# A change to a kernel

A Trainium2 kernel in raw Bass. Each change is traced through the code before it is run; then its result is given, and at the end why.

## The inputs

From the reference program:

~~~python
D_MODEL = 1024
BATCH = 1
SEQ = 512
DEPTH = 2
MEM_LEN = 256
D_FF = 2816
FFN_RES = 0.5
EPS = 1e-6
MIX_W = D_MODEL
CONV_W = D_MODEL // 4
CONV_LEN = 3
HG_HEAD_DIM = 64
HG_W = 3 * D_MODEL // 8
HG_HEADS = HG_W // HG_HEAD_DIM
HG_EXP_CLIP = 80.0
RW_HEAD_DIM = 64
RW_W = MIX_W - CONV_W - HG_W
RW_HEADS = RW_W // RW_HEAD_DIM
RW_DECAY_RANK = 64
RW_A_RANK = 64
RW_G_RANK = 128
RW_PROJ = 3 * RW_W + RW_DECAY_RANK + RW_A_RANK + RW_G_RANK
RW_SPLITS = (RW_W, 2 * RW_W, 3 * RW_W, 3 * RW_W + RW_DECAY_RANK, 3 * RW_W + RW_DECAY_RANK + RW_A_RANK)
RW_DECAY_SCALE = 0.606531
RW_GN_EPS = 64e-5
CONV_PROJ = 3 * CONV_W
HG_PROJ = 4 * HG_W
IN_W = CONV_PROJ + HG_PROJ + RW_PROJ
CHUNK = 64
XA_HEADS = 4
XA_HEAD_DIM = D_MODEL // XA_HEADS
DEPTH_2 = 1
A_HEADS = 4
A_QK_DIM = 64
A_V_DIM = 2 * A_QK_DIM
B_HEADS = 4
B_HEAD_DIM = 64
DILATED_PATTERNS = ((128, 1), (512, 4), (2048, 16))
DILATED_BLK = 128
C_HEADS = 4
C_HEAD_DIM = 64
IDX_HEADS = 8
IDX_DIM = 64
TOPK_MAX = 256
def setup_inputs(seed=0):
    out = dict(first_inputs(seed))
    for name, value in second_inputs(seed + 1).items():
        if name != "x":
            out[name + "_2"] = value
    return out
def setup_inputs(seed=0):
    import zlib
    import numpy as np
    out = dict(_drawn_inputs(seed))
    spreads = {}
    factors = {'conv_b': 3.071,
     'hgrn_lb_logits': 6.726,
     'hgrn_norm': 4.168,
     'rwkv_k_k': 6.96,
     'rwkv_ln_w': 4.694,
     'xattn_norm': 8.0,
     'mem_norm': 7.561,
     'ffn2_norm': 3.686,
     'lam_q1_2': 5.905,
     'lam_k1_2': 5.002,
     'norm_mem_2': 5.256,
     'norm_memkv_2': 3.691,
     'conv_b_2': 11.724,
     'lam_q2_2': 3.824,
     'lam_k2_2': 3.001}
    for name, (base, spread) in spreads.items():
        noise = np.random.default_rng([zlib.crc32(name.encode()), seed]).standard_normal(out[name].shape)
        drawn = base * np.exp(spread * noise) if base else spread * noise
        out[name] = jnp.asarray(drawn.astype(out[name].dtype))
    for name, factor in factors.items():
        out[name] = (out[name] * factor).astype(out[name].dtype)
    return out
~~~

## The kernel

This version passes the check below. Parts that the changes do not touch are left out, as marked.

~~~python
from contextlib import ExitStack, contextmanager
import math
import numpy as np
import concourse.bass as bass
from concourse import mybir
F32 = mybir.dt.float32
F32R = mybir.dt.float32r
I32 = mybir.dt.int32
ALU = mybir.AluOpType
ACT = mybir.ActivationFunctionType
AX = mybir.AxisListType
P = 128
D = 1024
S = 512
# ... lines 15 to 17 left out
KD = D // P
KF = DFF // P
C = 64
NCH = S // C
# ... lines 22 to 85 left out
def stage(nc, *signals):
    with ExitStack() as held:
        sems = [held.enter_context(nc.semaphore(name)) for name in signals]
        with nc.Block(no_gpsimd_drain=True) as block:
            yield (block, *sems)
        first, last = min(s.num for s in sems), max(s.num for s in sems)
        nc.all_engine_barrier(sems_to_clear=range(first, last + 1))
def chain(engine, sem):
    count = [0]
    def link(instruction):
        instruction.then_inc(sem, 1)
        count[0] += 1
        engine.wait_ge(sem, count[0])
    return link
def flat(unit):
    return unit.rearrange("p a t -> p (a t)")
# ... lines 102 to 106 left out
class Core:
    def __init__(self, nc, held):
        self.nc = nc
        at = (nc.sbuf_base + 31) // 32 * 32
# ... lines 111 to 125 left out
        self.gate = sb("gate", [P, 7, S], at + 2 * HALF * kb2)
# ... lines 127 to 147 left out
        self.ps = held.enter_context(nc.psum_tensor("ps", [P, 8, 512], F32))
# ... lines 149 to 153 left out
        last = max(s.num for s in self.loaded)
# ... lines 155 to 157 left out
    def c(self, name):
        return self.const[:, CONST[name][0]:CONST[name][0] + CONST[name][1]]
    def v1(self, name, k):
        return self.vec1[:, VEC1[name][0] + k:VEC1[name][0] + k + 1]
    def v2(self, name, k):
        return self.vec2[:, VEC2[name][0] + k:VEC2[name][0] + k + 1]
    def eps(self, n=0):
        return self.small[:, 126 + n:127 + n]
# ... lines 166 to 189 left out
        self.core, self.w, self.then = core, w, then
        self.halved, self.parted, self.used = halved, parted, used
        self.base = [n - core.ahead * 16 for n in core.n_loaded]
        self.loaded_ahead = core.ahead
        full, rest = divmod(w.n_slots, SLOTS)
        core.n_loaded = [self.base[j] + 16 * (full + (j < rest)) + (16 if then else 0) for j in range(SLOTS)]
        core.ahead = 1 if then else 0
    def sync(self, sp):
        core, w = self.core, self.w
# ... lines 199 to 216 left out
        core, width = self.core, self.w.width
# ... lines 218 to 222 left out
        core, width = self.core, self.w.width
# ... lines 224 to 227 left out
        core = self.core
# ... lines 229 to 263 left out
        self.core, self.gain = core, gain
        self.root = core.tail[:, 4 * S:5 * S]
    def begin(self, rooted, inverted, whole, upper, ready):
        self.rooted, self.inverted, self.whole, self.upper, self.ready = rooted, inverted, whole, upper, ready
    def scalar(self, act):
        core = self.core
# ... lines 270 to 274 left out
        core = self.core
# ... lines 276 to 293 left out
        self.core = core
# ... lines 295 to 305 left out
def linear(core, w, k_tiles, finish, source=None, then=None, rhs=None, on="scalar", n_tok=S, sums=False):
# ... lines 307 to 315 left out
        def _(sp):
            stream.sync(sp)
# ... lines 318 to 342 left out
        def _(act):
            def square(i, j):
                act.wait_ge(out_done, i * SLOTS + (j + 1))
                act.activation(core.tail[:, j * S:(j + 1) * S],
                               core.resid[:, bass.ds(i * SLOTS + j, 1), :].rearrange("p a t -> p (a t)"),
                               ACT.Square).then_inc(squared, 1)
            mine = take(act) if on == "scalar" else square if sums else lambda i, j: None
            split = lambda i, j, first: stream.split_hi(act, i, j, first)
            with_source(act, w.n_slots, split, mine, source.scalar if source is not None else None)
        @block.vector
        def _(dve):
            split = lambda i, j, first: stream.split_lo(dve, i, j, first)
            mine = take(dve) if on == "vector" else lambda i, j: None
            with_source(dve, w.n_slots, split, mine, source.vector if source is not None else None)
# ... lines 357 to 362 left out
def into(dst, first=0):
# ... lines 364 to 372 left out
def natural_linear(core, w, x, tok_tiles, dst, then=None):
# ... lines 374 to 376 left out
    with stage(nc, "halved", "parted", "used", "copied") as (block, halved, parted, used, copied):
        stream = Stream(core, w, then, halved, parted, used)
        @block.sync
        def _(sp):
            stream.sync(sp)
# ... lines 382 to 396 left out
        def _(act):
# ... lines 398 to 401 left out
            for g in range(groups):
                act.wait_ge(used, SLOTS * (g + 1))
                for t in range(tok_tiles):
                    src = core.ps[:, 3 * g + t, :] if tok_tiles <= 3 else core.ps[:, (4 * g + t) % 8, :]
                    act.activation(dst[:, t, g * 512:(g + 1) * 512], src, ACT.Copy).then_inc(copied, 1)
        @block.vector
        def _(dve):
            for g in range(groups):
                for j in range(SLOTS):
                    stream.split_lo(dve, g, j, g == 0)
def rms_norm(core, src, gain, n_tok=S, dst=None, parts=None):
    nc = core.nc
    sq = flat(core.scr[:, :, :])
    root = sq[:, KD * n_tok:(KD + 1) * n_tok]
    whole = sq[:, 0:KD * n_tok].rearrange("p (k t) -> p k t", k=KD)
    with stage(nc, "squared", "summed", "rooted", "inverted", "scaled", "upper", "lower") as (
            block, squared, summed, rooted, inverted, scaled, upper, lower):
        @block.scalar
        def _(act):
            for k in range(KD):
                act.activation(sq[:, k * n_tok:(k + 1) * n_tok], src(k), ACT.Square).then_inc(squared, 1)
            act.wait_ge(summed, 1)
            act.activation(root, core.ps[:, 0, 0:n_tok], ACT.Sqrt, bias=core.eps(), scale=1.0 / D).then_inc(rooted, 1)
            if parts:
                for k in range(KD):
                    act.wait_ge(scaled, k + 1)
                    act.activation(parts[0][:, k, :], whole[:, k, :], ACT.Copy).then_inc(upper, 1)
        @block.tensor
        def _(pe):
            for k in range(KD):
                pe.wait_ge(squared, k + 1)
                last = pe.matmul(core.ps[:, 0, 0:n_tok], core.c("ones"), sq[:, k * n_tok:(k + 1) * n_tok],
                                 start=(k == 0), stop=(k == KD - 1))
            last.then_inc(summed, 1)
        @block.vector
        def _(dve):
# ... lines 438 to 440 left out
            for k in range(KD):
                to = whole[:, k, :] if parts else dst(k)
# ... lines 443 to 448 left out
def sum_squares(core):
    sq = flat(core.scr[:, :, :])
    with stage(core.nc, "squared") as (block, squared):
        @block.scalar
        def _(act):
            for k in range(KD):
                act.activation(sq[:, k * S:(k + 1) * S], core.resid[:, k, :], ACT.Square).then_inc(squared, 1)
        @block.tensor
        def _(pe):
            for k in range(KD):
                pe.wait_ge(squared, k + 1)
                pe.matmul(core.ps[:, 7, :], core.c("ones"), sq[:, k * S:(k + 1) * S], start=(k == 0),
                          stop=(k == KD - 1))
# ... lines 462 to 467 left out
def gated_in(core, w, source=None, then=None):
    nc = core.nc
    gate, whole = core.gate[:, 0:2, :], core.gate[:, 2:4, :]
# ... lines 471 to 477 left out
        def _(sp):
            stream.sync(sp)
        @block.tensor
        def _(pe):
            stream.multiply(pe, KD, x_parts(core), S,
                            lambda i, j: pe.wait_ge(whole_done, i * 2 + (j // 2 + 1 - 2)), ready)
        @block.scalar
        def _(act):
            def take(i, j):
                if j % 2:
                    return
                act.wait_ge(used, i * SLOTS + (j + 1))
                act.activation(gate[:, j // 2, :], core.ps[:, j, :], ACT.Silu).then_inc(gate_done, 1)
            with_source(act, w.n_slots, lambda i, j, first: stream.split_hi(act, i, j, first), take,
                        source.scalar if source is not None else None)
# ... lines 493 to 508 left out
def swiglu(core, w_in, w_out, layer, gain, scale, then, gate=gated_in):
# ... lines 510 to 519 left out
    ps = core.ps
# ... lines 521 to 611 left out
    linear(core, o, KD, onto(core, 1.0), Mixed(core), then, on="vector", sums=True)
# ... lines 613 to 630 left out
    ps = core.ps
# ... lines 632 to 634 left out
        def _(pe):
            for n, (src, _) in enumerate(moves):
                for q in range(4):
                    if n >= 2:
                        pe.wait_ge(copied_v if n % 2 else copied_a, 4 * (n // 2 - 1) + q + 1)
                    for m in range(3):
                        last = pe.transpose(ps[:, 4 * (n % 2) + q, m * P:(m + 1) * P], src(m, q),
                                            core.c("ident"))
                    last.then_inc(turned, 1)
        @block.scalar
        def _(act):
            for n in range(0, n_moves, 2):
                for q in range(4):
                    act.wait_ge(turned, 4 * n + q + 1)
                    act.activation(moves[n][1][:, q, :], ps[:, q, 0:384], ACT.Copy).then_inc(copied_a, 1)
        @block.vector
        def _(dve):
            for n in range(1, n_moves, 2):
                for q in range(4):
                    dve.wait_ge(turned, 4 * n + q + 1)
                    dve.tensor_copy(moves[n][1][:, q, :], ps[:, 4 + q, 0:384]).then_inc(copied_v, 1)
def half(h):
    return slice(C * h, C * h + C)
SYSTEMS = [(m, h, c) for m in range(3) for h in range(2) for c in range(NCH)]
def by_head(ps, base, m, h, c, n=1):
# ... lines 660 to 662 left out
def hgrn(core, layer):
    nc, ps, big = core.nc, core.ps, core.big
    u = [core.scr[:, n, :] for n in range(9)]
    three = lambda a: a.rearrange("p (m t) -> p m t", m=3)
    q, k, v, g = (big[:, n:n + 3, :] for n in (HQ, HF, HI, HG))
    b, gates_e, t2, t3 = u[0], u[1], u[2], u[3]
    qe, ke = u[4], u[5]
    v_n, ke_n = (u[n].rearrange("p (q f) -> p q f", q=4) for n in (6, 7))
    att = u[8]
# ... lines 672 to 674 left out
    with stage(nc, "step_v", "step_a", "clipped", "exp_done", "soft", "ranged", "ln_done", "f_used", "kgate", "cum",
# ... lines 676 to 710 left out
        def _(act):
# ... lines 712 to 716 left out
            act.activation(qe, qe, ACT.Ln, bias=core.c("ones")[:, 0:1]).then_inc(soft, 1)
# ... lines 718 to 720 left out
            act.activation(f, f, ACT.Sigmoid, scale=-1.0).then_inc(kgate, 1)
# ... lines 722 to 726 left out
            act.activation(qe, b, ACT.Exp).then_inc(grown, 1)
    to_token_major(core, [(tokens_of(v), v_n), (tokens_of(three(ke)), ke_n)])
    gap, pair = [u[1], u[5]], [u[2], u[3]]
    with stage(nc, "step", "gapped", "grown", "formed", "scored", "picked") as (
            block, step, gapped, grown, formed, scored, picked):
        @block.vector
        def _(dve):
            link = chain(dve, step)
            link(dve.memset(att, 0.0))
# ... lines 736 to 743 left out
            def form(n):
# ... lines 745 to 748 left out
                for side, x in ((1, q), (0, k)):
                    dve.tensor_tensor(cut(pair[n % 2])[:, :, side], cut(gap[n % 2])[:, :, side],
                                      cut(flat(x))[:, :, side], ALU.mult).then_inc(formed, 1)
            def pick(n):
# ... lines 753 to 756 left out
                for half_banks in range(4):
                    bank = 4 * (n % 2) + half_banks
                    dve.copy_predicated(
                        att[:, half_banks * 384:(half_banks + 1) * 384].rearrange("p (n t) -> p n t", t=C),
                        mask.bitcast(I32).unsqueeze(1).to_broadcast([P, 6, C]),
                        ps[:, bank, 0:384].rearrange("p (n t) -> p n t", t=C)).then_inc(picked, 1)
# ... lines 763 to 771 left out
        def _(act):
            for n in range(len(LEVELS)):
                act.wait_ge(gapped, 2 * (n + 1))
                act.activation(gap[n % 2], gap[n % 2], ACT.Exp).then_inc(grown, 1)
        @block.tensor
        def _(pe):
            for n in range(len(LEVELS) + 1):
                if n:
                    pe.wait_ge(formed, 2 * n)
                if n >= 2:
                    pe.wait_ge(picked, 4 * (n - 1))
                for m, h, c in SYSTEMS:
                    cols = slice(c * C, (c + 1) * C)
                    src = three(pair[(n - 1) % 2])[half(h), m, cols]
                    last = pe.matmul(by_head(ps, 4 * (n % 2), m, h, c), k[half(h), m, cols] if n == 0 else src,
                                     q[half(h), m, cols] if n == 0 else src, start=True, stop=True)
                last.then_inc(scored, 1)
# ... lines 789 to 817 stand in the diff
                link(dve.tensor_tensor(s3(state[:, c + 1, :]), s3(state[:, c, :]),
                                       dv[:, :, c:c + 1].to_broadcast([P, 3, C]), ALU.mult))
                link(dve.tensor_tensor(state[:, c + 1, :], state[:, c + 1, :], kv[:, c, :], ALU.add))
# ... lines 821 to 868 stand in the diff
            for h in range(2):
                for c in range(r, NCH, 2):
                    q = c // 2
                    at = slice((2 * m + h) * C, (2 * m + h + 1) * C)
                    last = pe.matmul(ps[half(h), 2 * r + q // 2, q % 2 * 192 + m * C:q % 2 * 192 + (m + 1) * C],
                                     left[half(r), q, at], right[half(r), q, at], start=True, stop=True)
    last.then_inc(done, 1)
def take_updates(act, ps, kv, taken):
    dst = kv.rearrange("p (b q r) f -> p b q r f", b=2, r=2)
    for bank in range(4):
# ... lines 879 to 889 stand in the diff
    r = c % 2
    n = (h * 4 + c // 2) * 3 + m
    return ps[half(r), base + 3 * r + n // 8, n % 8 * C:(n % 8 + 1) * C]
def parity_banks(ps, r):
    return ps[half(r), 3 * r:3 * r + 3, :].rearrange("p b t -> p (b t)")
def rwkv(core, w2a2, g2, layer):
    nc, ps, big = core.nc, core.ps, core.big
    s = [core.scr[:, n, :] for n in range(9)]
    a = [flat(big[:, 3 * n:3 * n + 3, :]) for n in range(9)]
    spare = core.spare
    three = lambda x: x.rearrange("p (m t) -> p m t", m=3)
    r, k, v = a[6], a[7], a[8]
    mixed = core.scr[:, :, :].rearrange("p a t -> p (a t)")[:, 0:11 * S].rearrange("p (m t) -> p m t", m=11)
    p11 = big[:, RR:RG + 1, :]
    lora_w = s[8][:, 0:768].rearrange("p (n c) -> p n c", n=2)
    log_w, gate_a, cum_w, kk = s[4], s[5], s[6], s[7]
    g, bonus = a[0], a[1]
    ar = flat(big[:, 6:12, :]).rearrange("p (w m c t) -> p w m c t", w=2, m=3, c=NCH)
# ... lines 908 to 910 left out
    chunks = lambda x: x.rearrange("p (m c t) -> p m c t", m=3, c=NCH)
    with stage(nc, "lora", "step", "mixed", "squashed", "low_rank", "opened", "lora_g") as (
            block, lora, step, mixed_done, squashed, low_rank, opened, lora_g):
        @block.sync
        def _(sp):
            sp.dma_start(lora_w[:, 0, :], w2a2[bass.ds(layer, 1)].rearrange("a p c -> (a p) c")).then_inc(lora, 16)
            sp.dma_start(lora_w[:, 1, :], g2[bass.ds(layer, 1)].rearrange("a p c -> (a p) c")).then_inc(lora_g, 16)
        @block.vector
        def _(dve):
            link = chain(dve, step)
            link(dve.tensor_tensor(mixed[:, :, 1:S], p11[:, :, 0:S - 1], p11[:, :, 1:S], ALU.subtract))
            link(dve.tensor_scalar(mixed[:, :, 0:1], p11[:, :, 0:1], -1.0, None, ALU.mult))
            for m in reversed(range(11)):
                dve.scalar_tensor_tensor(p11[:, m, :], mixed[:, m, :], core.v1("mu", m), p11[:, m, :], ALU.mult,
                                         ALU.add).then_inc(mixed_done, 1)
# ... lines 926 to 928 left out
            for m in range(3):
                link(dve.tensor_tensor_scan(three(cum_w)[:, m], core.c("runs"), three(log_w)[:, m], 0.0, ALU.mult,
                                            ALU.add))
        @block.scalar
        def _(act):
# ... lines 934 to 937 left out
            for m in range(3):
                act.wait_ge(low_rank, m + 1)
                act.activation(three(log_w)[:, m], ps[:, m, :], ACT.Sigmoid, bias=core.v1("w0", m)).then_inc(opened, 1)
            for m in range(3):
                act.wait_ge(low_rank, m + 4)
                act.activation(three(gate_a)[:, m], ps[:, 3 + m, :], ACT.Sigmoid, bias=core.v1("a0", m)).then_inc(opened, 1)
            for m in range(3):
                act.wait_ge(low_rank, m + 7)
                act.activation(three(g)[:, m], ps[:, (6 + m) % 8, :], ACT.Copy).then_inc(opened, 1)
# ... lines 947 to 962 left out
    with stage(nc, "step", "squared", "summed", "rooted", "rated", "bonus_sum", "shifted", "grown") as (
# ... lines 964 to 966 left out
        def _(dve):
            link = chain(dve, step)
            dve.tensor_tensor(e_prev, cum_w, log_w, ALU.subtract).then_inc(shifted, 1)
# ... lines 970 to 998 left out
        def _(pe):
            pe.wait_ge(squared, 1)
            for m in range(3):
                last = pe.matmul(ps[:, m, :], core.c("pair"), three(norm)[:, m], start=True, stop=True)
            last.then_inc(summed, 1)
            pe.wait_ge(rated, 1)
            for m in range(3):
                last = pe.matmul(ps[:, 3 + m, :], core.c("pair"), three(prod)[:, m], start=True, stop=True)
            last.then_inc(bonus_sum, 1)
        @block.scalar
        def _(act):
            act.wait_ge(summed, 1)
            act.activation(three(norm), ps[:, 0:3, :], ACT.Sqrt).then_inc(rooted, 1)
            act.wait_ge(shifted, 1)
            act.activation(e_in, cum_w, ACT.Exp).then_inc(grown, 1)
            act.activation(e_out, cum_w, ACT.Exp, scale=-1.0).then_inc(grown, 1)
            act.activation(e_prev, e_prev, ACT.Exp).then_inc(grown, 1)
    v_n, k_n, b_n, a_n = (s[n].rearrange("p (q f) -> p q f", q=4) for n in range(4))
    to_token_major(core, [(tokens_of(three(v)), v_n), (tokens_of(three(k_hat)), k_n),
                          (tokens_of(three(b_hat)), b_n), (tokens_of(three(a_flat)), a_n)])
    n_t, ka, rb, rk, inv = s[4], s[5], s[6], s[7], s[8]
    inv_t, x, n_level = a[4], a[5], a[7]
# ... lines 1021 to 1023 left out
    with stage(nc, "made", "masked", "inverse", "step") as (block, made, masked, inverse, step):
        hv = lambda buf, h: place(buf)[:, 4 * h:4 * h + 4]
        @block.tensor
        def _(pe):
# ... lines 1028 to 1036 left out
            for h in range(2):
# ... lines 1038 to 1042 left out
                last.then_inc(made, 1)
        @block.vector
        def _(dve):
            link = chain(dve, step)
            for n, (from_a, from_r) in enumerate(((n_t, rb), (ka, rk))):
                for h in range(2):
                    dve.wait_ge(made, 2 * n + h + 1)
                    dve.tensor_tensor(hv(from_a, h), wide(0)[:, 4 * h:4 * h + 4], many(core.c("before"), 4, 3),
                                      ALU.mult).then_inc(masked, 1)
                    dve.tensor_tensor(hv(from_r, h), wide(1)[:, 4 * h:4 * h + 4], many(core.c("upto"), 4, 3),
                                      ALU.mult).then_inc(masked, 1)
            for h in range(2):
                dve.wait_ge(made, 5 + h)
# ... lines 1056 to 1059 left out
            dve.tensor_tensor(place(inv_t), place(n_t), many(core.c("lev")[:, 0:C], 8), ALU.mult).then_inc(inverse, 1)
            dve.wait_ge(inverse, 2)
            inv_q = inv.rearrange("p (b n t) -> p b n t", b=4, n=6)
            dve.tensor_tensor(inv_q, inv_q, many(core.c("eye"), 4), ALU.add).then_inc(step, 1)
            dve.wait_ge(inverse, 3)
            dve.tensor_tensor(place(inv_t), place(inv_t), many(core.c("eye"), 8), ALU.add).then_inc(step, 1)
            dve.wait_ge(step, 2)
    n_merge = len(LEVELS) - 1
    with stage(nc, "cut", "made_x", "took_x", "made_t", "took_t", "made_tt", "took_tt") as (
            block, cut_n, made_x, took_x, made_t, took_t, made_tt, took_tt):
        def products(pe, r, lhs, rhs, done):
            for m in range(3):
                for h in range(2):
                    for c in range(r, NCH, 2):
                        last = pe.matmul(by_parity(ps, 0, m, h, c), att_of(lhs, m, h, c), att_of(rhs, m, h, c),
                                         start=True, stop=True)
            last.then_inc(done, 1)
        @block.tensor
        def _(pe):
            for n in range(n_merge):
# ... lines 1080 to 1084 left out
                if n < n_merge - 1:
                    for r in range(2):
                        pe.wait_ge(took_x, 2 * n + r + 1)
                        products(pe, r, inv_t, x, made_t)
                for r in range(2):
# ... lines 1090 to 1093 left out
                    products(pe, r, x, inv_t, made_tt)
        @block.scalar
        def _(act):
            for n in range(n_merge):
                for r in range(2):
                    act.wait_ge(made_x, 2 * n + r + 1)
                    act.activation(x[half(r), :], parity_banks(ps, r), ACT.Copy).then_inc(took_x, 1)
        @block.vector
        def _(dve):
# ... lines 1103 to 1106 left out
            for n in range(n_merge):
                if n < n_merge - 1:
                    dve.wait_ge(made_x, 2 * (n + 1))
                    cut(n + 1)
                    for r in range(2):
                        dve.wait_ge(made_t, 2 * n + r + 1)
                        dve.tensor_tensor(inv[half(r), :], inv[half(r), :], parity_banks(ps, r),
                                          ALU.add).then_inc(took_t, 1)
                for r in range(2):
                    dve.wait_ge(made_tt, 2 * n + r + 1)
                    dve.tensor_tensor(inv_t[half(r), :], inv_t[half(r), :], parity_banks(ps, r),
                                      ALU.add).then_inc(took_tt, 1)
    q1, from_v = a[6], a[7]
    from_state = spare[:, 0:U3]
    state = spare[:, U3:U3 + 9 * 192].rearrange("p (c f) -> p c f", c=9)
    kv = a[8].rearrange("p (c f) -> p c f", c=NCH)
    u_all, y = s[8], a[5]
    head = lambda m, h: slice((2 * m + h) * C, (2 * m + h + 1) * C)
# ... lines 1125 to 1156 stand in the diff
        def _(pe):
            for c in range(NCH):
                pe.wait_ge(s_done, c + 1)
                for h in range(2):
                    for m in range(3):
                        last = pe.matmul(ps[half(c % 2), h, m * C:(m + 1) * C],
# ... lines 1163 to 1237 stand in the diff
QT = S // P
def block2_small(core, lam_in, idx_in):
    nc = core.nc
    lam = core.small[:, 56:64]
    w = core.scr[:, 7, 0:KD * 72].rearrange("p (k n) -> p k n", k=KD)
    x = core.spare[:, 0:KD * S].rearrange("p (k t) -> p k t", k=KD)
    with stage(nc, "lam_in", "idx_in", "step", "prod", "summed", "exped", "keyed", "weighed", "taken", "joined") as (
            block, lam_there, idx_there, step, prod, summed, exped, keyed, weighed, taken, joined):
        @block.sync
        def _(sp):
            sp.dma_start(lam[0:64, 0:4], lam_in).then_inc(lam_there, 16)
            sp.dma_start(core.scr[:, 7, 0:KD * 72], idx_in).then_inc(idx_there, 16)
        @block.vector
        def _(dve):
            link = chain(dve, step)
            dve.tensor_tensor(core.spare[:, 0:KD * S], flat(core.x_hi[:, :, :]).bitcast(F32),
                              flat(core.x_lo[:, :, :]).bitcast(F32), ALU.add).then_inc(joined, 1)
# ... lines 1255 to 1259 left out
            link(dve.tensor_scalar(core.small[:, 64:65], core.small[:, 64:65], -LAM_INIT, None, ALU.add))
# ... lines 1261 to 1263 left out
        def _(act):
            act.wait_ge(summed, 1)
            act.activation(lam[:, 6:8], core.ps[:, 0, 0:2], ACT.Exp).then_inc(exped, 1)
            act.wait_ge(keyed, 1)
            act.activation(core.big[:, IK, :], core.ps[:, 1, :], ACT.Copy).then_inc(taken, 1)
        @block.tensor
        def _(pe):
            pe.wait_ge(prod, 1)
            pe.matmul(core.ps[:, 0, 0:2], core.c("ones")[0:64, :], lam[0:64, 4:6], start=True, stop=True).then_inc(summed, 1)
# ... lines 1273 to 1284 left out
def select_keys_and_bias(core, rel_bias, reach_rows, reach_flags, skewed):
    nc, ps = core.nc, core.ps
    bias = core.scr[:, 0:4, :].rearrange("p a t -> p (a t)").rearrange("p (h k) -> p h k", h=HEADS)
# ... lines 1288 to 1295 left out
    with stage(nc, "scored", "clipped", "added", "step", "maxed0", "maxed1", "maxed2", "out0", "out1", "out2",
               "rows_in", "table_in", "flags_in", "made", "copied", "kept", "shifted") as (
# ... lines 1298 to 1300 left out
        def _(sp):
# ... lines 1302 to 1304 left out
            sp.wait_ge(copied, HEADS)
# ... lines 1306 to 1308 left out
            sp.dma_start(bias, bass.AP(tensor=skewed.tensor, offset=P - 1,
                                       ap=[[row - 1, P], [REACH, HEADS], [1, S]])).then_inc(shifted, 16)
            sp.wait_ge(shifted, 16)
# ... lines 1312 to 1330 left out
        def _(act):
            for n in range(n_parts):
# ... lines 1333 to 1336 left out
                act.activation(part[:, n % 2, 0:(i + 1) * P], ps[:, n % 4, 0:(i + 1) * P], ACT.Relu,
                               scale=64 ** -0.5).then_inc(clipped, 1)
# ... lines 1339 to 1344 left out
        def _(dve):
# ... lines 1346 to 1360 left out
            for i in range(1, QT):
                at = work[:, i - 1, i * P:(i + 1) * P]
# ... lines 1363 to 1377 left out
def block2_attention(core):
    nc, ps, big = core.nc, core.ps, core.big
    bias = core.scr[:, 0:4, :].rearrange("p a t -> p (a t)").rearrange("p (h k) -> p h k", h=HEADS)
# ... lines 1381 to 1384 left out
    v_n = flat(big[:, VN:VN + 8, :]).rearrange("p (t f) -> p t f", t=QT)
# ... lines 1386 to 1395 left out
    with stage(nc, "scored", "biased", "topped", "exped", "inverted", "shared", "turned", "turned_out", "gathered",
# ... lines 1397 to 1400 left out
        def _(pe):
# ... lines 1402 to 1417 left out
            def gather(n):
# ... lines 1419 to 1422 left out
                at = h * P if h < 4 else (2 * A_HEADS + h - 4) * C
                to = ps[:, 6 + n % 2, 0:P] if h < 4 else ps[half(h % 2), 6 + n % 2, 0:P]
# ... lines 1425 to 1515 left out
    sq = core.scr[:, 5:9, 0:S]
    with stage(nc, "squared", "summed", "rooted", "step") as (block, squared, summed, rooted, step):
        @block.scalar
        def _(act):
            act.activation(sq, out[:, 0:4, :], ACT.Square).then_inc(squared, 1)
            act.wait_ge(summed, 1)
            act.activation(sq, ps[:, 0:4, :], ACT.Sqrt, bias=core.eps(), scale=1.0 / P).then_inc(rooted, 1)
        @block.tensor
        def _(pe):
            pe.wait_ge(squared, 1)
            for h in range(4):
                last = pe.matmul(ps[:, h, :], core.c("ones"), sq[:, h, :], start=True, stop=True)
            last.then_inc(summed, 1)
        @block.vector
        def _(dve):
            link = chain(dve, step)
            dve.wait_ge(rooted, 1)
            link(dve.reciprocal(sq, sq))
            link(dve.tensor_scalar(core.small[:, 65:66], core.v2("subln", 0), 1.0 - LAM_INIT, None, ALU.mult))
            for h in range(4):
                link(dve.scalar_tensor_tensor(out[:, h, :], out[:, h, :], core.small[:, 65:66], sq[:, h, :], ALU.mult,
                                              ALU.mult))
def conv_gated_in(core, w, source, then, half_no):
# ... lines 1539 to 1541 left out
    with stage(nc, "halved", "parted", "used", "raw_in", "tap", "conv_done", "gate_done", "whole_done", "upper_done",
# ... lines 1543 to 1552 left out
        def _(sp):
            stream.sync(sp)
        @block.tensor
        def _(pe):
            stream.multiply(pe, KD, x_parts(core), S, lambda i, j: pe.wait_ge(raw_in, i * SLOTS + (j + 1 - SLOTS)),
                            ready)
# ... lines 1559 to 1571 left out
        def _(dve):
            def take(i, j):
                n = j // 2
                dve.wait_ge(raw_in, i * SLOTS + (j + 1))
                to = conv[:, j, :]
# ... lines 1577 to 1603 left out
        core = Core(nc, held)
        core.skewed = skewed
# ... lines 1606 to 1615 left out
        finish_out(core, out, raw=until <= 14)
# ... lines 1617 to 1620 left out
        def _(sp):
            for (dst, src), sem in zip(moves, there):
                sp.dma_start(dst, src).then_inc(sem, 16)
            if ahead is not None:
                for j in range(SLOTS):
                    ahead.load(core, sp, 0, j)
            for sem in there:
                sp.wait_ge(sem, 16)
    if ahead is not None:
        core.n_loaded = [n + 16 for n in core.n_loaded]
        core.ahead = 1
# ... lines 1632 to 1661 left out
        def _(act):
            act.wait_ge(shifted, L)
            act.activation(core.small[:, 8:8 + 3 * L], core.small[:, 8:8 + 3 * L], ACT.Exp).then_inc(exped, 1)
def layer_of_block1(core, io, layer, reached):
    v1 = lambda name: lambda k: core.v1(name, k)
# ... lines 1667 to 1680 left out
    linear(core, mix_out, KD, onto(core, 1.0), Mixed(core), query, on="vector", sums=True)
# ... lines 1682 to 1718 left out
        def _(sp):
            sp.dma_start(out, core.resid[:, :, :]).then_inc(stored, 16)
            sp.wait_ge(stored, 16)
# ... lines 1722 to 1785 left out
~~~

## The check

Each version is built for the chip and then run in the instruction-level simulator with its race detector on. The run must end, and the outputs must be finite and agree with the reference within bounds. A version can fail by a data race, a semaphore race, a deadlock, NaN or inf, wrong values, a read of memory that it has not written, or a refusal by the build. The simulator fills memory that was never written with NaN and refuses most reads of bytes that still belong to an earlier tile.

## Change 1, to the kernel above

~~~diff
--- before.py
+++ after.py
@@ -789,29 +789,47 @@
     o = three(u[2])
     kv = u[3].rearrange("p (c f) -> p c f", c=NCH)
     state = core.spare[:, 0:9 * 192].rearrange("p (c f) -> p c f", c=9)
-    with stage(nc, "inside", "added", "taken", "step", "carried", "crossed", "summed_v") as (
-            block, inside, added, taken, step, carried, crossed, summed_v):
-        @block.tensor
-        def _(pe):
-            chunk_outputs(pe, ps, inside, lambda m, h, c: [
-                (v_n[half(c % 2), c // 2, (2 * m + h) * C:(2 * m + h + 1) * C], att_of(att, m, h, c))])
-            pe.wait_ge(taken, 3)
+    sq, root = three(u[0]), three(u[1])
+    with stage(nc, "inside", "added", "taken", "copied", "step", "carried", "crossed", "summed_v", "squared", "meant",
+               "rooted", "inverted", "scaled") as (
+            block, inside, added, taken, copied, step, carried, crossed, summed_v, squared, meant, rooted, inverted,
+            scaled):
+        @block.tensor
+        def _(pe):
             chunk_updates(pe, ps, added, ke_n, v_n)
-            pe.wait_ge(taken, 7)
+            for m in range(3):
+                if m == 2:
+                    pe.wait_ge(taken, 2)
+                chunk_outputs(pe, ps, inside, lambda m, h, c: [
+                    (v_n[half(c % 2), c // 2, (2 * m + h) * C:(2 * m + h + 1) * C], att_of(att, m, h, c))], 4, [m])
             pe.wait_ge(carried, 1)
-            state_outputs(pe, ps, crossed, state, lambda m, h, c: three(qe)[half(h), m, c * C:(c + 1) * C])
-        @block.scalar
-        def _(act):
-            for m in range(3):
-                act.wait_ge(inside, m + 1)
-                copy_by_parity(act, ps, m, o, taken)
+            pe.wait_ge(taken, 4)
+            for m in range(3):
+                if m:
+                    pe.wait_ge(copied, m)
+                state_outputs(pe, ps, crossed, state, lambda m, h, c: three(qe)[half(h), m, c * C:(c + 1) * C], 2, [m])
+            for m in range(3):
+                pe.wait_ge(copied, 3)
+                pe.wait_ge(squared, m + 1)
+                pe.matmul(ps[:, m, :], core.c("pair"), sq[:, m, :], start=True, stop=True).then_inc(meant, 1)
+        @block.scalar
+        def _(act):
             act.wait_ge(added, 1)
             take_updates(act, ps, kv, taken)
+            for m in range(3):
+                act.wait_ge(inside, m + 1)
+                copy_by_parity(act, ps, m, o, copied, 4)
+            for m in range(3):
+                act.wait_ge(summed_v, 2 * (m + 1))
+                act.activation(sq[:, m, :], o[:, m, :], ACT.Square).then_inc(squared, 1)
+            for m in range(3):
+                act.wait_ge(meant, m + 1)
+                act.activation(root[:, m, :], ps[:, m, :], ACT.Sqrt, bias=core.eps(), scale=1.0 / C).then_inc(rooted, 1)
         @block.vector
         def _(dve):
             link = chain(dve, step)
             link(dve.memset(state[:, 0, :], 0.0))
-            dve.wait_ge(taken, 7)
+            dve.wait_ge(taken, 4)
             dv = dec.rearrange("p (m c) -> p m c", m=3)
             for c in range(NCH):
                 s3 = lambda x: x.rearrange("p (m e) -> p m e", m=3)
@@ -821,48 +839,39 @@
             dve.engine_nop().then_inc(carried, 1)
             for m in range(3):
                 dve.wait_ge(crossed, m + 1)
+                dve.wait_ge(copied, m + 1)
                 for h in range(2):
-                    dve.tensor_tensor(o[half(h), m, :], o[half(h), m, :], ps[half(h), 2 * m + h, :],
+                    dve.tensor_tensor(o[half(h), m, :], o[half(h), m, :], ps[half(h), (2 * m + h + 2) % 8, :],
                                       ALU.add).then_inc(summed_v, 1)
             dve.wait_ge(summed_v, 6)
-    head_rms = [(o[:, m, :], core.y[:, 2 + m, :], core.v1("hgrn_norm", m), g[:, m, :]) for m in range(3)]
-    with stage(nc, "squared", "summed", "rooted", "step") as (block, squared, summed, rooted, step):
-        sq, root = three(u[0]), three(u[1])
-        @block.scalar
-        def _(act):
-            act.activation(flat(sq), flat(o), ACT.Square).then_inc(squared, 1)
-            act.wait_ge(summed, 1)
-            act.activation(root, ps[:, 0:3, :], ACT.Sqrt, bias=core.eps(), scale=1.0 / C).then_inc(rooted, 1)
-        @block.tensor
-        def _(pe):
-            pe.wait_ge(squared, 1)
-            for m in range(3):
-                last = pe.matmul(ps[:, m, :], core.c("pair"), sq[:, m, :], start=True, stop=True)
-            last.then_inc(summed, 1)
-        @block.vector
-        def _(dve):
-            link = chain(dve, step)
-            dve.wait_ge(rooted, 1)
-            link(dve.reciprocal(flat(root), flat(root)))
-            for m, (src, dst, gain, gate) in enumerate(head_rms):
-                link(dve.scalar_tensor_tensor(dst, src, gain, root[:, m, :], ALU.mult, ALU.mult))
-                link(dve.tensor_tensor(dst, dst, gate, ALU.mult))
+            for m in range(3):
+                dve.wait_ge(rooted, m + 1)
+                dve.reciprocal(root[:, m, :], root[:, m, :]).then_inc(inverted, 1)
+            for m in range(3):
+                dve.wait_ge(inverted, m + 1)
+                dve.scalar_tensor_tensor(core.y[:, 2 + m, :], o[:, m, :], core.v1("hgrn_norm", m), root[:, m, :],
+                                         ALU.mult, ALU.mult).then_inc(scaled, 1)
+            for m in range(3):
+                dve.wait_ge(scaled, m + 1)
+                dve.tensor_tensor(core.y[:, 2 + m, :], core.y[:, 2 + m, :], g[:, m, :], ALU.mult).then_inc(inverted, 1)
+            dve.wait_ge(inverted, 6)
 def att_of(att, m, h, c):
     at = ((h * 4 + c // 2) * 3 + m) * C
     return att[half(c % 2), at:at + C]
-def chunk_outputs(pe, ps, done, terms):
-    for m in range(3):
+def chunk_outputs(pe, ps, done, terms, base=0, tiles=range(3)):
+    for m in tiles:
         for r in range(2):
             for h in range(2):
                 for c in range(r, NCH, 2):
                     pairs = terms(m, h, c)
                     for n, (lhs, rhs) in enumerate(pairs):
-                        last = pe.matmul(ps[half(h), 2 * m + r, c // 2 * C:(c // 2 + 1) * C], lhs, rhs,
+                        last = pe.matmul(ps[half(h), (base + 2 * m + r) % 8, c // 2 * C:(c // 2 + 1) * C], lhs, rhs,
                                          start=(n == 0), stop=(n == len(pairs) - 1))
         last.then_inc(done, 1)
-def copy_by_parity(act, ps, m, o, taken):
+def copy_by_parity(act, ps, m, o, taken, base=0):
     dst = o[:, m, :].rearrange("p (q r t) -> p r q t", r=2, t=C)
-    act.activation(dst, ps[:, 2 * m:2 * m + 2, 0:256].rearrange("p r (q t) -> p r q t", t=C), ACT.Copy).then_inc(taken, 1)
+    bank = (base + 2 * m) % 8
+    act.activation(dst, ps[:, bank:bank + 2, 0:256].rearrange("p r (q t) -> p r q t", t=C), ACT.Copy).then_inc(taken, 1)
 def chunk_updates(pe, ps, done, left, right):
     for r in range(2):
         for m in range(3):
@@ -879,11 +888,11 @@
         r, b = divmod(bank, 2)
         act.activation(dst[:, b, :, r, :], ps[:, bank, 0:384].rearrange("p (q f) -> p q f", q=2),
                        ACT.Copy).then_inc(taken, 1)
-def state_outputs(pe, ps, done, state, q):
-    for m in range(3):
+def state_outputs(pe, ps, done, state, q, base, tiles):
+    for m in tiles:
         for h in range(2):
             for c in range(NCH):
-                last = pe.matmul(ps[half(h), 2 * m + h, c * C:(c + 1) * C], state[half(h), c, m * C:(m + 1) * C],
+                last = pe.matmul(ps[half(h), (base + 2 * m + h) % 8, c * C:(c + 1) * C], state[half(h), c, m * C:(m + 1) * C],
                                  q(m, h, c), start=True, stop=True)
         last.then_inc(done, 1)
 def by_parity(ps, base, m, h, c):
@@ -1125,32 +1134,41 @@
     with stage(nc, "made", "taken") as (block, made, taken):
         @block.tensor
         def _(pe):
-            for m, h, c in SYSTEMS:
-                last = pe.matmul(by_parity(ps, 0, m, h, c), att_of(ka, m, h, c), v_n[half(c % 2), c // 2, head(m, h)],
-                                 start=True, stop=True)
-            last.then_inc(made, 1)
-            pe.wait_ge(taken, 2)
-            for m, h, c in SYSTEMS:
-                last = pe.matmul(by_parity(ps, 0, m, h, c), att_of(inv_t, m, h, c), att_of(q1, m, h, c), start=True,
-                                 stop=True)
-            last.then_inc(made, 1)
-            pe.wait_ge(taken, 4)
-            chunk_outputs(pe, ps, made, lambda m, h, c: [
-                (a_n[half(c % 2), c // 2, head(m, h)], att_of(inv_t, m, h, c))])
+            for r in range(2):
+                for m in range(3):
+                    for h in range(2):
+                        for c in range(r, NCH, 2):
+                            last = pe.matmul(by_parity(ps, 0, m, h, c), att_of(ka, m, h, c),
+                                             v_n[half(r), c // 2, head(m, h)], start=True, stop=True)
+                last.then_inc(made, 1)
+            for r in range(2):
+                pe.wait_ge(taken, r + 1)
+                for m in range(3):
+                    for h in range(2):
+                        for c in range(r, NCH, 2):
+                            last = pe.matmul(by_parity(ps, 0, m, h, c), att_of(inv_t, m, h, c), att_of(q1, m, h, c),
+                                             start=True, stop=True)
+                last.then_inc(made, 1)
+            for m in range(3):
+                if m:
+                    pe.wait_ge(taken, 2 + m)
+                chunk_outputs(pe, ps, made, lambda m, h, c: [
+                    (a_n[half(c % 2), c // 2, head(m, h)], att_of(inv_t, m, h, c))], 6, [m])
             pe.wait_ge(taken, 7)
             chunk_updates(pe, ps, made, k_n, v_n)
         @block.scalar
         def _(act):
             for n, dst in enumerate((q1, from_v)):
-                act.wait_ge(made, n + 1)
-                for p in range(2):
-                    act.activation(dst[half(p), :], parity_banks(ps, p), ACT.Copy).then_inc(taken, 1)
-            for m in range(3):
-                act.wait_ge(made, 3 + m)
-                copy_by_parity(act, ps, m, three(from_state), taken)
-            act.wait_ge(made, 6)
+                for r in range(2):
+                    act.wait_ge(made, 2 * n + r + 1)
+                    act.activation(dst[half(r), :], parity_banks(ps, r), ACT.Copy).then_inc(taken, 1)
+            for m in range(3):
+                act.wait_ge(made, 5 + m)
+                copy_by_parity(act, ps, m, three(from_state), taken, 6)
+            act.wait_ge(made, 8)
             take_updates(act, ps, kv, taken)
-    with stage(nc, "step", "u_made", "u_done", "s_made", "s_done") as (block, step, u_made, u_done, s_made, s_done):
+    with stage(nc, "step", "u_made", "u_done", "s_made", "s_done", "crossed", "inside", "copied", "summed_v") as (
+            block, step, u_made, u_done, s_made, s_done, crossed, inside, copied, summed_v):
         m3 = lambda t: t.rearrange("p (m e) -> p m e", m=3)
         held = lambda t, c: t.rearrange("p (h q f) -> p h q f", h=2, q=4)[half(c % 2), :, c // 2, :]
         @block.tensor
@@ -1163,75 +1181,100 @@
                                          three(from_state)[half(h), m, c * C:(c + 1) * C],
                                          state[half(h), c, m * C:(m + 1) * C], start=True, stop=True)
                 last.then_inc(u_made, 1)
+                if c >= 2:
+                    pe.wait_ge(summed_v, 2 * (c - 1))
+                for h in range(2):
+                    for m in range(3):
+                        last = pe.matmul(ps[half(h), 4 + 2 * (c % 2) + h, m * C:(m + 1) * C], state[half(h), c, m * C:(m + 1) * C],
+                                         ar[half(h), 1, m, c], start=True, stop=True)
+                last.then_inc(crossed, 1)
                 pe.wait_ge(u_done, c + 1)
                 for m in range(3):
                     for h in range(2):
                         last = pe.matmul(ps[half(h), 2, m * C:(m + 1) * C], b_n[half(c % 2), c // 2, head(m, h)],
                                          att_of(u_all, m, h, c), start=True, stop=True)
                 last.then_inc(s_made, 1)
+                if c:
+                    pe.wait_ge(copied, c)
+                for m in range(3):
+                    for h in range(2):
+                        to = ps[half(h), 3, m * C:(m + 1) * C]
+                        pe.matmul(to, att_of(u_all, m, h, c), att_of(rb, m, h, c), start=True, stop=False)
+                        last = pe.matmul(to, v_n[half(c % 2), c // 2, head(m, h)], att_of(rk, m, h, c), start=False,
+                                         stop=True)
+                last.then_inc(inside, 1)
+        @block.scalar
+        def _(act):
+            for c in range(NCH):
+                act.wait_ge(inside, c + 1)
+                act.activation(chunks(y)[:, :, c, :], m3(ps[:, 3, 0:192]), ACT.Copy).then_inc(copied, 1)
         @block.vector
         def _(dve):
             link = chain(dve, step)
             dve.memset(state[:, 0, :], 0.0).then_inc(s_done, 1)
             dve.wait_ge(s_done, 1)
             dv = dec.rearrange("p (m c) -> p m c", m=3)
+            def add_crossed(c):
+                dve.wait_ge(crossed, c + 1)
+                dve.wait_ge(copied, c + 1)
+                for h in range(2):
+                    at = chunks(y)[half(h), :, c, :]
+                    dve.tensor_tensor(at, at, m3(ps[half(h), 4 + 2 * (c % 2) + h, 0:192]),
+                                      ALU.add).then_inc(summed_v, 1)
             for c in range(NCH):
                 link(dve.tensor_tensor(kv[:, c, :], kv[:, c, :], state[:, c, :], ALU.add))
                 dve.wait_ge(u_made, c + 1)
                 dve.tensor_tensor(held(u_all, c), held(from_v, c), ps[half(c % 2), 0:2, 0:192], ALU.add).then_inc(u_done, 1)
+                if c:
+                    add_crossed(c - 1)
                 dve.wait_ge(s_made, c + 1)
                 link(dve.tensor_tensor(state[:, c + 1, :], kv[:, c, :], ps[:, 2, 0:192], ALU.add))
                 dve.tensor_tensor(m3(state[:, c + 1, :]), m3(state[:, c + 1, :]),
                                   dv[:, :, c:c + 1].to_broadcast([P, 3, C]), ALU.mult).then_inc(s_done, 1)
                 dve.wait_ge(s_done, c + 2)
-    with stage(nc, "inside", "taken", "crossed", "summed_v", "mean_sum", "centred", "squared", "var_sum", "rooted",
-               "step") as (block, inside, taken, crossed, summed_v, mean_sum, centred, squared, var_sum, rooted, step):
-        root, sq = s[4], s[5]
-        @block.tensor
-        def _(pe):
-            chunk_outputs(pe, ps, inside, lambda m, h, c: [
-                (att_of(u_all, m, h, c), att_of(rb, m, h, c)),
-                (v_n[half(c % 2), c // 2, head(m, h)], att_of(rk, m, h, c))])
-            pe.wait_ge(taken, 3)
-            state_outputs(pe, ps, crossed, state, lambda m, h, c: ar[half(h), 1, m, c])
-            pe.wait_ge(summed_v, 6)
-            for m in range(3):
-                last = pe.matmul(ps[:, m, :], core.c("pair"), three(y)[:, m], start=True, stop=True)
-            last.then_inc(mean_sum, 1)
-            pe.wait_ge(squared, 1)
-            for m in range(3):
-                last = pe.matmul(ps[:, 3 + m, :], core.c("pair"), three(sq)[:, m], start=True, stop=True)
-            last.then_inc(var_sum, 1)
-        @block.scalar
-        def _(act):
-            for m in range(3):
-                act.wait_ge(inside, m + 1)
-                copy_by_parity(act, ps, m, three(y), taken)
-            act.wait_ge(centred, 1)
-            act.activation(sq, y, ACT.Square).then_inc(squared, 1)
-            act.wait_ge(var_sum, 1)
-            act.activation(three(root), ps[:, 3:6, :], ACT.Sqrt, bias=core.eps(1), scale=1.0 / C).then_inc(rooted, 1)
-        @block.vector
-        def _(dve):
-            link = chain(dve, step)
-            for m in range(3):
-                dve.wait_ge(crossed, m + 1)
-                dve.wait_ge(taken, m + 1)
-                for h in range(2):
-                    dve.tensor_tensor(three(y)[half(h), m], three(y)[half(h), m], ps[half(h), 2 * m + h, :],
-                                      ALU.add).then_inc(summed_v, 1)
-            dve.wait_ge(summed_v, 6)
-            dve.wait_ge(mean_sum, 1)
-            dve.scalar_tensor_tensor(three(y), ps[:, 0:3, :], -1.0 / C, three(y), ALU.mult, ALU.add).then_inc(centred, 1)
-            dve.wait_ge(rooted, 1)
-            dve.wait_ge(centred, 1)
-            link(dve.reciprocal(root, root))
-            link(dve.tensor_tensor(y, y, root, ALU.mult))
-            for m in range(3):
-                link(dve.tensor_scalar(three(y)[:, m], three(y)[:, m], core.v1("ln_w", m), core.v1("ln_b", m), ALU.mult,
-                                       ALU.add))
-            link(dve.tensor_tensor(y, y, bonus, ALU.add))
-            link(dve.tensor_tensor(flat(core.y[:, 5:8, :]), y, g, ALU.mult))
+            add_crossed(NCH - 1)
+            dve.wait_ge(summed_v, 2 * NCH)
+    with stage(nc, "meant", "centred", "squared", "var_sum", "rooted", "inverted", "scaled", "shifted", "gated") as (
+            block, meant, centred, squared, var_sum, rooted, inverted, scaled, shifted, gated):
+        root, sq = three(s[4]), three(s[5])
+        tile = lambda t, m: three(t)[:, m]
+        @block.tensor
+        def _(pe):
+            for m in range(3):
+                pe.matmul(ps[:, m, :], core.c("pair"), tile(y, m), start=True, stop=True).then_inc(meant, 1)
+            for m in range(3):
+                pe.wait_ge(squared, m + 1)
+                pe.matmul(ps[:, 3 + m, :], core.c("pair"), sq[:, m], start=True, stop=True).then_inc(var_sum, 1)
+        @block.scalar
+        def _(act):
+            for m in range(3):
+                act.wait_ge(centred, m + 1)
+                act.activation(sq[:, m], tile(y, m), ACT.Square).then_inc(squared, 1)
+            for m in range(3):
+                act.wait_ge(var_sum, m + 1)
+                act.activation(root[:, m], ps[:, 3 + m, :], ACT.Sqrt, bias=core.eps(1), scale=1.0 / C).then_inc(rooted, 1)
+        @block.vector
+        def _(dve):
+            for m in range(3):
+                dve.wait_ge(meant, m + 1)
+                dve.scalar_tensor_tensor(tile(y, m), ps[:, m, :], -1.0 / C, tile(y, m), ALU.mult,
+                                         ALU.add).then_inc(centred, 1)
+            for m in range(3):
+                dve.wait_ge(rooted, m + 1)
+                dve.reciprocal(root[:, m], root[:, m]).then_inc(inverted, 1)
+            dve.wait_ge(squared, 3)
+            for m in range(3):
+                dve.wait_ge(inverted, m + 1)
+                dve.scalar_tensor_tensor(tile(y, m), tile(y, m), core.v1("ln_w", m), root[:, m], ALU.mult,
+                                         ALU.mult).then_inc(scaled, 1)
+            for m in range(3):
+                dve.wait_ge(scaled, m + 1)
+                dve.scalar_tensor_tensor(tile(y, m), tile(y, m), core.v1("ln_b", m), tile(bonus, m), ALU.add,
+                                         ALU.add).then_inc(shifted, 1)
+            for m in range(3):
+                dve.wait_ge(shifted, m + 1)
+                dve.tensor_tensor(core.y[:, 5 + m, :], tile(y, m), tile(g, m), ALU.mult).then_inc(gated, 1)
+            dve.wait_ge(gated, 3)
 A_HEADS, B_HEADS, C_HEADS, IDX = 4, 4, 4, 8
 HEADS = A_HEADS + B_HEADS + C_HEADS
 AQ, AK, BQ, BK, CQ, CK, IQ, VN, IK = 0, 4, 8, 10, 12, 14, 16, 20, 28
~~~

### Trace

1. Hunks in the diff's order.
   - `hgrn` output stage: updates go to banks 0-3 first and outputs start at base 4. The state outputs start at base 2 and the RMS norm moves into this stage. `sq`/`root` sit in `u[0]`/`u[1]`, and `copied`, `squared`, `meant`, `rooted`, `inverted`, `scaled` are new.
   - DVE part of that stage: the bank becomes `(2 * m + h + 2) % 8`, and the old norm stage is removed.
   - Helpers: `base` and `tiles` arguments.
   - `rwkv` `made`/`taken` stage: split by parity r, with outputs at base 6.
   - `rwkv` recurrence: `crossed` in banks 4-7, `inside` in bank 3, ACT copies into `y`.
   - `rwkv` norm: per tile, in banks 0-5.

2. HGRN, PE against `take_updates`. `chunk_updates` writes banks `2 * r + q // 2`, that is 0-3, and raises `added` to 1. Outputs use `(4+2m+r)%8`: m=0 banks 4,5; m=1 banks 6,7; m=2 banks 0,1. Could m=2 overwrite updates that are still unread? `if m == 2: pe.wait_ge(taken, 2)` follows two ACT copies, which take banks 0 and 1 in loop order. ACT may then still read 2,3, which are other banks. Closed.

3. HGRN, state outputs. Banks `(2+2m+h)%8`: m=0 banks 2,3; m=1 banks 4,5; m=2 banks 6,7. `pe.wait_ge(taken, 4)` frees 2,3. `copied >= 1` means ACT has read 4,5 (`copy_by_parity` base 4 gives bank 4, then 6, then 0). `copied >= 2` frees 6,7. DVE reads the same formula after `crossed >= m+1`, and its `copied >= m+1` orders the ACT write of `o[:, m, :]`. These agree bank for bank.

4. HGRN, deadlock question. `carried` needs DVE, which needs `taken` 4, which needs only `added`. ACT then waits for `inside` 3, which PE issues before waiting on `carried`. ACT squares wait for `summed_v` 2, 4, 6, and none of these depends on `meant`. No cycle.

5. HGRN, norm matmuls into banks 0,1,2. Banks 0,1 held the m=2 outputs, and `pe.wait_ge(copied, 3)` follows their read. Bank 2 held the state output of m=0, h=0; its overwrite (m=2) waits for `squared` 3, hence `summed_v` 6. DVE may still read banks 4-7 when bank 0 is written, which is disjoint. ACT's Sqrt reads bank m after `meant >= m+1`.

6. HGRN, SBUF reuse. `u[0]` and `u[1]` are `b` and `gates_e`/`gap[0]`; does anything in the stage still need them? The stage reads `v_n` (u[6]), `ke_n` (u[7]), `att` (u[8]), `qe` (u[4]), `kv` (u[3]), `o` (u[2]). The place of `dec` is left out, but its reads all precede `carried`, and the first `sq` write follows `summed_v` 2, which follows `crossed` and so `carried`. Safe wherever it lies.

7. HGRN, `inverted` is raised by two loops. The reciprocals raise it to 3. The waits for 1..3 stand in the second loop, before the third loop issues any increment on the same engine, so no later increment can meet them. The last wait is 6. Read-after-write on DVE is covered: reciprocal to `inverted`, `scaled` to the gate product. The Trainium skill's VectorE page says the drain alone does not make such a pair safe, and each pair here has a semaphore. The arithmetic matches: o·gain·root·g.

8. Helper signatures. `state_outputs` now requires `base, tiles`; its one remaining printed call passes `2, [m]`, and the rwkv call is replaced by inline matmuls. The slice `bank:bank + 2` starts at 4,6,0 or 6,0,2, so its end never passes 8.

9. RWKV `made` stage. `by_parity` uses banks 3r..3r+2 on `half(r)`, n//8 reaching 2. `made`: 1,2 for ka·v; 3,4 for inv_t·q1; 5,6,7 outputs; 8 updates. ACT waits for 2n+r+1 = 1,2,3,4, then 5+m, then 8. The second product for r waits for `taken >= r+1`: exactly `q1[half(r)]` written and banks 3r..3r+2 read.

10. RWKV outputs at base 6: m=0 banks 6,7, untouched by 0-5; m=1 banks 0,1 after `taken` 3 (r=0 `from_v` read); m=2 banks 2,3 after `taken` 4, which includes bank 3 of r=1. Updates to 0-3 wait for `taken` 7. Row tiles: r selects both the lhs half and the bank, so the two row tiles never share a bank at once, as the Trainium skill's PSUM page demands.

11. RWKV recurrence, banks. `u_made`: 0,1; state update: 2; `inside`: 3; `crossed`: 4,5 for even c, 6,7 for odd c. c=0 has no reuse. At c=2 PE waits for `summed_v` 2, that is `add_crossed(0)`, both halves. c=7: `summed_v` 12 = chunks 0..5, and banks 6,7 were last used by chunk 5. Bank 3 at c waits for `copied` c.

12. RWKV recurrence, cycles. DVE trip c runs `add_crossed(c-1)` before waiting for `s_made` c+1. It needs `crossed` c and `copied` c, both resting on PE's trip c-1, whose `inside` needs `copied` c-1. PE trip c raises `s_made` after `u_done` c+1, which DVE signals before `add_crossed`. No ring. After the loop `add_crossed(7)` brings `summed_v` to 16 = 2·NCH.

13. Bank 3 accumulation. Each (m, h) issues `start=True, stop=False` and at once the `start=False` matmul on the same columns. The next start clears bits over the bank on its quadrants, but finished columns keep their data and no group is open across it. Both terms use row half `c % 2`, and PE's waits on `copied` separate the chunks. In `crossed`, row half h goes with bank offset h.

14. `y` = `a[5]` is now written during the recurrence. `ar` is big rows 6-11 (`a[2]`, `a[3]`), `inv_t` a[4], `from_v` a[7], `kv` a[8]; `x`, the former holder of a[5], was last used in the merge stage. ACT may write chunk c+1 while DVE adds into chunk c. Are they disjoint? The view `p m c t` gives columns m·512+c·64..+63, so no byte is shared. ACT's [P,3,64] copy covers both partition halves, and `copied >= c+1` orders it before the add. Each u_all chunk PE reads was written before `u_done` c+1 and is not rewritten.

15. RWKV norm. PE reads `y` m before `meant`, and DVE rewrites it only after. ACT squares after `centred`; variances use banks 3-5, away from 0-2. DVE's later read of its own centred `y` has no direct `centred` wait. `dve.wait_ge(squared, 3)` closes it, because ACT's squares waited for `centred`. Then y·ln_w·root, + ln_b + bonus, ·g equals the old formula; `scaled`, `shifted`, `gated` order each read. Each vector operation has at most one PSUM input.

16. Weighing. Nothing remains open. The riskiest new access is the `crossed` ping-pong with bank 3 drained by ACT inside the recurrence; `pe.wait_ge(summed_v, 2 * (c - 1))` and `pe.wait_ge(copied, c)` close it. The forecast is that the version passes.

Verdict before the run: it passes the check (chance of passing: 92 in 100).

### Result

The version passed the check.

## Why change 1 passed

A near version failed with a data race:

~~~text
PsumBankConflict: PSUM bank conflict (core 0): DVE READ(ps) and the earlier PE WRITE(ps) both use PSUM bank 5, partitions 0-31, and nothing orders them: the earlier instruction is PE instruction #3913 and engine DVE is only synchronized with PE instructions through #3910.
Prior Instruction I-5713 :  PE Matmult out=[dt.float32@ps_set+2880:[[4096, 64], [1, 64]]] in=[dt.float32@big_55_set+5696:[[14848, 64], [1, 64]], dt.float32@spare_52_set+1856:[[8192, 64], [1, 64]]] start_tensor_calc=True stop_tensor_calc=True tile_size=(64, 64) tile_position=(0, 0) 
[cut]
~~~

From that version to this one:

~~~diff
--- before.py
+++ after.py
@@ -1186,6 +1186,5 @@
                 for h in range(2):
                     for m in range(3):
-                        at = c % 2 * 192 + m * C
-                        last = pe.matmul(ps[half(h), 5 + h, at:at + C], state[half(h), c, m * C:(m + 1) * C],
+                        last = pe.matmul(ps[half(h), 4 + 2 * (c % 2) + h, m * C:(m + 1) * C], state[half(h), c, m * C:(m + 1) * C],
                                          ar[half(h), 1, m, c], start=True, stop=True)
                 last.then_inc(crossed, 1)
@@ -1196,9 +1195,9 @@
                                          att_of(u_all, m, h, c), start=True, stop=True)
                 last.then_inc(s_made, 1)
-                if c >= 2:
-                    pe.wait_ge(copied, c - 1)
+                if c:
+                    pe.wait_ge(copied, c)
                 for m in range(3):
                     for h in range(2):
-                        to = ps[half(h), 3 + c % 2, m * C:(m + 1) * C]
+                        to = ps[half(h), 3, m * C:(m + 1) * C]
                         pe.matmul(to, att_of(u_all, m, h, c), att_of(rb, m, h, c), start=True, stop=False)
                         last = pe.matmul(to, v_n[half(c % 2), c // 2, head(m, h)], att_of(rk, m, h, c), start=False,
@@ -1209,5 +1208,5 @@
             for c in range(NCH):
                 act.wait_ge(inside, c + 1)
-                act.activation(chunks(y)[:, :, c, :], m3(ps[:, 3 + c % 2, 0:192]), ACT.Copy).then_inc(copied, 1)
+                act.activation(chunks(y)[:, :, c, :], m3(ps[:, 3, 0:192]), ACT.Copy).then_inc(copied, 1)
         @block.vector
         def _(dve):
@@ -1221,5 +1220,5 @@
                 for h in range(2):
                     at = chunks(y)[half(h), :, c, :]
-                    dve.tensor_tensor(at, at, m3(ps[half(h), 5 + h, c % 2 * 192:(c % 2 + 1) * 192]),
+                    dve.tensor_tensor(at, at, m3(ps[half(h), 4 + 2 * (c % 2) + h, 0:192]),
                                       ALU.add).then_inc(summed_v, 1)
             for c in range(NCH):
~~~

The riskiest spot is the RWKV recurrence. PE writes `crossed` for chunk c while DVE's `add_crossed(c - 1)` may still be reading the previous result.

In the passing version the write goes to `ps[half(h), 4 + 2 * (c % 2) + h, ...]`: banks 4,5 for even c, 6,7 for odd. Neighbouring chunks therefore share no bank. Reuse two chunks later is held by `pe.wait_ge(summed_v, 2 * (c - 1))`: at c=2 it waits for 2, both halves of chunk 0.

The near version used banks `5 + h` for every chunk and separated chunks only by columns, `c % 2 * 192`. The named matmul writes ps offset 2880, which is bank 5 (2560) plus 320, that is 192 + 128. Its state offset 1856 is 1536 + 192 + 128. So it is chunk 1, m=2, h=0. The DVE read is likely `add_crossed(0)`, half 0. DVE was synchronized only through #3910, likely the last `u_made` matmul of chunk 1, three before #3913.

The rule comes from the message and the Trainium skill's PSUM page: a bank within a quadrant is the unit, so disjoint columns do not help.

Moving `inside` to bank 3 alone, under `pe.wait_ge(copied, c)`, frees bank 4 for the alternation.

The trace in hindsight. Step 11 decided it: it walked the 4,5 and 6,7 alternation and tied the reuse at c=2 and c=7 to `summed_v` 2 and 12, which recount correctly. Step 16 named this as the riskiest access. The pass settles, for the simulator, the ordering in steps 11 to 14. Step 6 did not know where `dec` lies, since that line is left out, but its ordering argument through `carried` did not need it. The helpers that steps 2 and 9 lean on are printed in full, partly in the listing and partly in the diff. Behaviour on the chip was not run.

To carry over. When an engine drains one chunk's PSUM result while PE writes the next, check that the two chunks differ in bank, not just in columns, and that a wait on the reader's count guards the bank's reuse.
